# FFN second projection: weight block sums formed on chip beside the first products, parked in DRAM tiles and read back later, with a new modulation load rate

A Trainium2 kernel in Tile, reviewed for correctness before it was run.

## The reference

~~~python
import math, functools
import jax, jax.numpy as jnp
from jax import lax
import numpy as np
D_MODEL = 1024
BATCH = 1
SEQ = 512
DEPTH = 2
D_FF = ((8 * D_MODEL // 3 + 127) // 128) * 128
FFN_HALF = 0.5
N_SUB = 3
ML_HEADS = 4
ML_QK = D_MODEL // 2
ML_V = D_MODEL
ML_DK = ML_QK // ML_HEADS
ML_DV = ML_V // ML_HEADS
ML_CHUNK = 64
ML_IN = 2 * ML_QK + 2 * ML_V + 2 * ML_HEADS
MB_EXPAND = 2
MB_DI = MB_EXPAND * D_MODEL
MB_HEADDIM = 64
MB_HEADS = MB_DI // MB_HEADDIM
MB_GROUPS = 4
MB_HPG = MB_HEADS // MB_GROUPS
MB_STATE = 128
MB_CONV = 4
MB_CHUNK = 128
MB_CONV_DIM = MB_DI + 2 * MB_GROUPS * MB_STATE
MB_IN = 2 * MB_DI + 2 * MB_GROUPS * MB_STATE + MB_HEADS
N_MLSTM_LAYERS = (DEPTH + 1) // 2
N_MAMBA_LAYERS = DEPTH // 2
EPS = 1e-6
kernel_name = "hybrid_mlstm_mamba2_macaron_adaln"
def rms_norm(x, g):
    xf = x.astype(jnp.float32)
    y = xf * lax.rsqrt(jnp.mean(xf * xf, axis=-1, keepdims=True) + EPS)
    return (y * g.astype(jnp.float32)).astype(x.dtype)
def _to_chunks(t, L):
    B, S = t.shape[:2]
    return jnp.moveaxis(t.reshape(B, S // L, L, *t.shape[2:]), 1, 0)
def _mlstm_chunk(carry, xs):
    C, n, m = carry
    q, k, v, ig, lf = xs
    L = q.shape[2]
    causal = jnp.tril(jnp.ones((L, L), dtype=bool))
    b = jnp.cumsum(lf, axis=-1)
    log_d = jnp.where(causal, b[..., :, None] - b[..., None, :] + ig[..., None, :], -jnp.inf)
    m_inter = b + m[..., None]
    m_t = jnp.maximum(jnp.max(log_d, axis=-1), m_inter)
    s = jnp.einsum('bhtd,bhsd->bhts', q, k) * jnp.exp(log_d - m_t[..., None])
    inter = jnp.exp(m_inter - m_t)
    num = jnp.einsum('bhts,bhsv->bhtv', s, v) + inter[..., None] * jnp.einsum('bhtd,bhdv->bhtv', q, C)
    den = jnp.sum(s, axis=-1) + inter * jnp.einsum('bhtd,bhd->bht', q, n)
    h = num / jnp.maximum(jnp.abs(den), jnp.exp(-m_t))[..., None]
    b_last = b[..., -1]
    log_w = b_last[..., None] - b + ig
    m_new = jnp.maximum(b_last + m, jnp.max(log_w, axis=-1))
    w = jnp.exp(log_w - m_new[..., None])
    decay = jnp.exp(b_last + m - m_new)
    C_new = decay[..., None, None] * C + jnp.einsum('bhs,bhsd,bhsv->bhdv', w, k, v)
    n_new = decay[..., None] * n + jnp.einsum('bhs,bhsd->bhd', w, k)
    return (C_new, n_new, m_new), h
def mlstm_mixer(h, w_in, b_gate, norm_w, w_out):
    B, S, _ = h.shape
    proj = h @ w_in
    q, k, v, o, gates = jnp.split(proj, [ML_QK, 2 * ML_QK, 2 * ML_QK + ML_V, 2 * ML_QK + 2 * ML_V], axis=-1)
    f32 = jnp.float32
    q = q.reshape(B, S, ML_HEADS, ML_DK).astype(f32)
    k = k.reshape(B, S, ML_HEADS, ML_DK).astype(f32) * (ML_DK ** -0.5)
    v = v.reshape(B, S, ML_HEADS, ML_DV).astype(f32)
    gates = gates.astype(f32) + b_gate.astype(f32)
    ig, fg = jnp.split(gates, 2, axis=-1)
    lf = jax.nn.log_sigmoid(fg)
    xs = tuple(jnp.swapaxes(_to_chunks(t, ML_CHUNK), 2, 3) for t in (q, k, v, ig, lf))
    carry0 = (jnp.zeros((B, ML_HEADS, ML_DK, ML_DV), f32),
              jnp.zeros((B, ML_HEADS, ML_DK), f32),
              jnp.zeros((B, ML_HEADS), f32))
    _, hs = lax.scan(_mlstm_chunk, carry0, xs)
    hs = jnp.moveaxis(jnp.swapaxes(hs, 2, 3), 0, 1).reshape(B, S, ML_HEADS, ML_DV)
    hs = hs * lax.rsqrt(jnp.mean(hs * hs, axis=-1, keepdims=True) + EPS)
    hs = hs.reshape(B, S, ML_V) * norm_w.astype(f32) * jax.nn.sigmoid(o.astype(f32))
    return hs.astype(h.dtype) @ w_out
def _ssd_chunk(state, xs, A):
    x, dt, Bc, Cc = xs
    Q = x.shape[1]
    causal = jnp.tril(jnp.ones((Q, Q), dtype=bool))
    a = jnp.cumsum(dt * A, axis=1)
    seg = jnp.where(causal[None, :, :, None, None], a[:, :, None] - a[:, None, :], -jnp.inf)
    w = jnp.einsum('btgn,bsgn->btsg', Cc, Bc)[..., None] * jnp.exp(seg) * dt[:, None]
    y = (jnp.einsum('btsgh,bsghp->btghp', w, x)
         + jnp.exp(a)[..., None] * jnp.einsum('btgn,bghpn->btghp', Cc, state))
    a_last = a[:, -1]
    ws = jnp.exp(a_last[:, None] - a) * dt
    state_new = (jnp.exp(a_last)[..., None, None] * state
                 + jnp.einsum('bsgn,bsgh,bsghp->bghpn', Bc, ws, x))
    return state_new, y
def mamba2_mixer(h, w_in, conv_w, conv_b, dt_bias, A_log, D_skip, norm_w, w_out):
    B, S, _ = h.shape
    f32 = jnp.float32
    proj = h @ w_in
    z, xbc, dt = jnp.split(proj, [MB_DI, MB_DI + MB_CONV_DIM], axis=-1)
    xbc = lax.conv_general_dilated(xbc, conv_w[:, None, :].astype(xbc.dtype), window_strides=(1,),
                                   padding=[(MB_CONV - 1, 0)], dimension_numbers=('NWC', 'WIO', 'NWC'),
                                   feature_group_count=MB_CONV_DIM)
    xbc = jax.nn.silu((xbc + conv_b).astype(f32))
    xs, Bm, Cm = jnp.split(xbc, [MB_DI, MB_DI + MB_GROUPS * MB_STATE], axis=-1)
    xs = xs.reshape(B, S, MB_GROUPS, MB_HPG, MB_HEADDIM)
    Bm = Bm.reshape(B, S, MB_GROUPS, MB_STATE)
    Cm = Cm.reshape(B, S, MB_GROUPS, MB_STATE)
    dt = jax.nn.softplus(dt.astype(f32) + dt_bias.astype(f32)).reshape(B, S, MB_GROUPS, MB_HPG)
    A = -jnp.exp(A_log.astype(f32)).reshape(MB_GROUPS, MB_HPG)
    chunks = tuple(_to_chunks(t, MB_CHUNK) for t in (xs, dt, Bm, Cm))
    state0 = jnp.zeros((B, MB_GROUPS, MB_HPG, MB_HEADDIM, MB_STATE), f32)
    _, ys = lax.scan(functools.partial(_ssd_chunk, A=A), state0, chunks)
    y = jnp.moveaxis(ys, 0, 1).reshape(B, S, MB_GROUPS, MB_HPG, MB_HEADDIM)
    y = y + D_skip.astype(f32).reshape(MB_GROUPS, MB_HPG)[..., None] * xs
    y = y.reshape(B, S, MB_DI) * jax.nn.silu(z.astype(f32))
    y = y.reshape(B, S, MB_GROUPS, MB_DI // MB_GROUPS)
    y = y * lax.rsqrt(jnp.mean(y * y, axis=-1, keepdims=True) + EPS)
    y = y.reshape(B, S, MB_DI) * norm_w.astype(f32)
    return y.astype(h.dtype) @ w_out
def swiglu(h, w1, w3, w2):
    return (jax.nn.silu(h @ w1) * (h @ w3)) @ w2
def sublayer(x, fn, g_pre, g_post, shift, scale, gate, weight):
    hmod = rms_norm(x, g_pre) * (1 + scale[:, None, :]) + shift[:, None, :]
    y = rms_norm(fn(hmod), g_post)
    return x + weight * gate[:, None, :] * y
def setup_inputs(seed: int = 0) -> dict:
    key = jax.random.key(seed)
    ks = jax.random.split(key, 24)
    D = D_MODEL
    nrm = lambda k, shape, fan_in: jax.random.normal(k, shape, jnp.float32) * (fan_in ** -0.5)
    u_dt = jax.random.uniform(ks[17], (N_MAMBA_LAYERS, MB_HEADS), jnp.float32)
    dt0 = jnp.exp(u_dt * (math.log(0.1) - math.log(1e-3)) + math.log(1e-3))
    ig_b = 0.5 * jax.random.normal(ks[12], (N_MLSTM_LAYERS, ML_HEADS), jnp.float32)
    fg_b = 3.0 + 3.0 * jax.random.uniform(ks[13], (N_MLSTM_LAYERS, ML_HEADS), jnp.float32)
    return {
        "x": jax.random.normal(ks[0], (BATCH, SEQ, D), jnp.float32),
        "c": jax.random.normal(ks[1], (BATCH, D), jnp.float32),
        "ada_w": 0.5 * nrm(ks[2], (DEPTH, D, 3 * N_SUB * D), D),
        "ada_b": 0.02 * jax.random.normal(ks[3], (DEPTH, 3 * N_SUB * D), jnp.float32),
        "norm_pre": 1.0 + 0.1 * jax.random.normal(ks[4], (DEPTH, N_SUB, D), jnp.float32),
        "norm_post": 1.0 + 0.1 * jax.random.normal(ks[5], (DEPTH, N_SUB, D), jnp.float32),
        "ffn_w1": nrm(ks[6], (DEPTH, 2, D, D_FF), D),
        "ffn_w3": nrm(ks[7], (DEPTH, 2, D, D_FF), D),
        "ffn_w2": nrm(ks[8], (DEPTH, 2, D_FF, D), D_FF),
        "ml_w_in": nrm(ks[9], (N_MLSTM_LAYERS, D, ML_IN), D),
        "ml_b_gate": jnp.concatenate([ig_b, fg_b], axis=-1),
        "ml_norm_w": 1.0 + 0.1 * jax.random.normal(ks[10], (N_MLSTM_LAYERS, ML_V), jnp.float32),
        "ml_w_out": nrm(ks[11], (N_MLSTM_LAYERS, ML_V, D), ML_V),
        "mb_w_in": nrm(ks[14], (N_MAMBA_LAYERS, D, MB_IN), D),
        "mb_conv_w": nrm(ks[15], (N_MAMBA_LAYERS, MB_CONV, MB_CONV_DIM), MB_CONV),
        "mb_conv_b": 0.02 * jax.random.normal(ks[16], (N_MAMBA_LAYERS, MB_CONV_DIM), jnp.float32),
        "mb_dt_bias": dt0 + jnp.log(-jnp.expm1(-dt0)),
        "mb_A_log": jnp.log(jax.random.uniform(ks[18], (N_MAMBA_LAYERS, MB_HEADS), jnp.float32, 1.0, 16.0)),
        "mb_D": 1.0 + 0.1 * jax.random.normal(ks[19], (N_MAMBA_LAYERS, MB_HEADS), jnp.float32),
        "mb_norm_w": 1.0 + 0.1 * jax.random.normal(ks[20], (N_MAMBA_LAYERS, MB_DI), jnp.float32),
        "mb_w_out": nrm(ks[21], (N_MAMBA_LAYERS, MB_DI, D), MB_DI),
    }
def reference(x, c, ada_w, ada_b, norm_pre, norm_post, ffn_w1, ffn_w3, ffn_w2,
              ml_w_in, ml_b_gate, ml_norm_w, ml_w_out,
              mb_w_in, mb_conv_w, mb_conv_b, mb_dt_bias, mb_A_log, mb_D, mb_norm_w, mb_w_out):
    B = x.shape[0]
    c_act = jax.nn.silu(c)
    for i in range(DEPTH):
        mod = (c_act @ ada_w[i] + ada_b[i]).reshape(B, N_SUB, 3, D_MODEL)
        j = i // 2
        if i % 2 == 0:
            mixer = lambda h, j=j: mlstm_mixer(h, ml_w_in[j], ml_b_gate[j], ml_norm_w[j], ml_w_out[j])
        else:
            mixer = lambda h, j=j: mamba2_mixer(h, mb_w_in[j], mb_conv_w[j], mb_conv_b[j], mb_dt_bias[j],
                                                mb_A_log[j], mb_D[j], mb_norm_w[j], mb_w_out[j])
        fns = (lambda h, i=i: swiglu(h, ffn_w1[i, 0], ffn_w3[i, 0], ffn_w2[i, 0]),
               mixer,
               lambda h, i=i: swiglu(h, ffn_w1[i, 1], ffn_w3[i, 1], ffn_w2[i, 1]))
        weights = (FFN_HALF, 1.0, FFN_HALF)
        for s in range(N_SUB):
            x = sublayer(x, fns[s], norm_pre[i, s], norm_post[i, s],
                         mod[:, s, 0], mod[:, s, 1], mod[:, s, 2], weights[s])
    return x
_drawn_inputs = setup_inputs
def setup_inputs(seed=0):
    import zlib
    import numpy as np
    out = dict(_drawn_inputs(seed))
    spreads = {}
    factors = {'mb_conv_b': 8.0, 'mb_D': 2.941}
    for name, (base, spread) in spreads.items():
        noise = np.random.default_rng([zlib.crc32(name.encode()), seed]).standard_normal(out[name].shape)
        drawn = base * np.exp(spread * noise) if base else spread * noise
        out[name] = __import__('jax').numpy.asarray(drawn.astype(out[name].dtype))
    for name, factor in factors.items():
        out[name] = (out[name] * factor).astype(out[name].dtype)
    return out
~~~

## The kernel before

This version passed the check below.

Parts that the change does not touch are left out, as marked.

~~~python
from contextlib import ExitStack, nullcontext
from itertools import chain
import concourse.bass as bass
import concourse.tile as tile
from concourse import mybir
from concourse.masks import make_identity
from concourse._compat import with_exitstack
F32 = mybir.dt.float32
F32R = mybir.dt.float32r
BF16 = mybir.dt.bfloat16
AF = mybir.ActivationFunctionType
ALU = mybir.AluOpType
P = 128
T = 512
D = 1024
ND = D // P
FF = 2816
NF = FF // P
NSUB = 3
DEPTH = 2
EPS = 1e-6
FULL = (0, T)
HA = (0, T // 2)
HB = (T // 2, T)
NT = T // P
LOG1P = [1.0, -0.49999892711639404, 0.33329710364341736, -0.24951615929603577,
         0.1966327428817749, -0.1526966691017151, 0.10543623566627502,
         -0.05637361481785774, 0.019542528316378593, -0.0031760570127516985]
HELD = 3
F_STAG = 4
KQ_STAG = 4
WOUT_0 = 3
WOUT_M = 5
START_W = (0,1,2)
HM_ACT = (1,)
START_R = (0,0,1,1,2,2,2,2)
START_L = 3
START_D = 2
START_M = 2
START_N = 2
START_A = 1
START_X = (2,3)
START_S = 4
N_SLOTS = 52
ADA_END = 20
ADA_R = (2.8,3,3,2)
@with_exitstack
def trunk(ctx: ExitStack, tc: tile.TileContext, i: dict, out: bass.AP):
    nc = tc.nc
    pool = lambda name, bufs=1, **k: ctx.enter_context(tc.tile_pool(name=name, bufs=bufs, **k))
    const = pool("const")
    xp = pool("xp")
    hmp = pool("hmp", 16)
    ygp = pool("ygp", 4)
    slp = pool("slp")
    rawp = pool("rawp", 4)
    whp = pool("whp", 3)
    wlp = pool("wlp", 3)
    accp = pool("accp", 1)
    smallp = pool("smallp", 4)
    mm = pool("mm", space=bass.MemoryType.PSUM)
    aux = pool("aux", space=bass.MemoryType.PSUM)
    act = nc.scalar.activation
    tt = nc.vector.tensor_tensor
    ts = nc.vector.tensor_scalar
    stt = nc.vector.scalar_tensor_tensor
    matmul = nc.tensor.matmul
    class Slots:
        def __init__(self, pl, tag, n):
            self.pl, self.tag = pl, tag
            self.free_, self.used = list(range(n)), {}
        def get(self, dt, name, cols=T):
            k = self.free_.pop(0)
            t = self.pl.tile([P, cols], dt, tag=f"{self.tag}{k}", name=name)
            self.used[id(t)] = (k, t)
            return t
        def free(self, *tiles):
            for t in tiles:
                self.free_.append(self.used.pop(id(t))[0])
# ... lines 80 to 84 left out
    def ps_mm(k=None):
        if k is None:
            k = mm_turn[mm_next[0] % len(mm_turn)]
            mm_next[0] += 1
        return mm.tile([P, T], F32, tag=f"mm{k}", name="mm")
    def ps_aux():
        return banks.get(F32, "aux")
    done_ps = banks.free
    def ps_ada():
        if banks.free_:
            ps = ps_aux()
            return ps, lambda: done_ps(ps)
        return ps_mm(), lambda: None
    def load_const(name):
        ap = i[name]
        t = const.tile(list(ap.shape), F32, name="c_" + name)
        nc.sync.dma_start(t, ap)
        return t
    c_in = load_const("c")
    x = []
    for t in range(NT):
        x.append(xp.tile([P, D], F32, name=f"x{t}"))
    ada_b = load_const("ada_b")
    n_pre = load_const("norm_pre")
    eps_t = const.tile([P, 1], F32, name="eps_t")
    nc.vector.memset(eps_t, EPS)
    ones = const.tile([P, P], F32, name="ones")
    nc.vector.memset(ones, 1.0)
    ident = const.tile([P, P], F32, name="ident")
    make_identity(nc, ident)
    ones_b = const.tile([P, 1], BF16, name="ones_b")
    nc.vector.memset(ones_b, 1.0)
    ones_r = const.tile([P, P], F32R, name="ones_r")
    nc.gpsimd.tensor_copy(ones_r, ones)
    mask = const.tile([P, T], F32, name="mask")
    nc.gpsimd.memset(mask, 1.0)
    mask_v = mask.rearrange("p (c t) -> p c t", t=P)
    nc.gpsimd.affine_select(out=mask_v, in_=mask_v, compare_op=ALU.is_ge, fill=0.0, base=0,
                            pattern=[[0, 4], [1, P]], channel_multiplier=-1)
    csil = const.tile([P, ND], F32, name="csil")
    act(csil, c_in, AF.Silu)
    def unit(src, n=1024, hold=False, soon=True):
        raw = rawp.tile([P, 1024], F32, tag="raw", name="raw")
        nc.sync.dma_start(raw[:, :n], src)
        if hold:
            step = T
            his = [slot(F32R, "wh") for _ in range(-(-n // T))]
            los = [slot(F32R, "wl") for _ in range(-(-n // T))]
        else:
            step = 1024
            his = [whp.tile([P, 1024], F32R, tag="wh", name="wh")]
            los = [wlp.tile([P, 1024], F32R, tag="wl", name="wl")]
        with tc.high_priority() if soon else nullcontext():
            for q, (hi, lo) in enumerate(zip(his, los)):
                a, b = q * step, min(q * step + step, n)
                act(hi[:, :b - a], raw[:, a:b], AF.Copy)
                tt(lo[:, :b - a], raw[:, a:b], hi[:, :b - a].bitcast(F32), ALU.subtract)
        def part(a, w):
            q = a // step
            c = slice(a - q * step, a - q * step + w)
            return his[q][:, c], los[q][:, c]
        part.tiles = his + los if hold else []
        return part
    def mm3(ps, stat, mov, first, last):
        matmul(ps, stat[0], mov[0], start=first, stop=False)
        matmul(ps, stat[0], mov[1], start=False, stop=False)
        matmul(ps, stat[1], mov[0], start=False, stop=last)
    def split(dst_h, dst_l, src):
        act(dst_h, src, AF.Copy)
        tt(dst_l, src, dst_h.bitcast(F32), ALU.subtract)
    A, SH, G = {}, {}, {}
    adaq, ready = [], []
    def ada_kind(l, s, kind):
        st = {}
        def step(kc):
            raw = rawp.tile([P, 1024], F32, tag="raw", name="raw")
            nc.sync.dma_start(raw, i["ada_w"][l * 9 + s * 3 + kind - 2, kc])
            if kc == 0:
                st["acc"] = accp.tile([P, 1024], F32, tag="acc", name="acc")
                ts(st["acc"], raw, csil[:, 0:1], None, ALU.mult)
            else:
                stt(st["acc"], raw, csil[:, kc:kc + 1], st["acc"], ALU.mult, ALU.add)
            if kc == ND - 1:
                acc = st["acc"]
                if kind == 2:
                    parts = []
                    for c in range(2):
                        parts.append((slot(F32R, "adah"), slot(F32R, "adal")))
                        split(*parts[c], acc[:, c * T:(c + 1) * T])
                    ready.append(lambda: gate_rows(parts))
                else:
                    parts = [slot(BF16, "adas", 1024) for _ in range(3)]
                    act(parts[0], acc, AF.Copy)
                    tt(acc, acc, parts[0], ALU.subtract)
                    act(parts[1], acc, AF.Copy)
                    tt(parts[2], acc, parts[1], ALU.subtract)
                    ready.append(lambda: columns(parts))
        def columns(parts):
            ps, done = ps_ada()
# ... lines 184 to 188 left out
            r = const.tile([P, ND], F32, name=f"mod{l}{s}{kind}")
# ... lines 190 to 192 left out
            if kind == 0:
                SH[l, s] = r
            else:
                stt(r, r, 1.0, n_pre[:, n0:n0 + ND], ALU.add, ALU.mult)
                A[l, s] = r
        def gate_rows(parts):
            G[l, s] = []
            for c in range(2):
                rows = []
                for name in ("gate_b", "norm_post"):
                    rows.append(slot(name="row"))
                    nc.sync.dma_start(rows[-1], i[name][l * 3 + s:l * 3 + s + 1, c * T:(c + 1) * T].to_broadcast([P, T]))
                ps, done = ps_ada()
                for q, t in enumerate(parts[c]):
                    matmul(ps, ones_r, t, start=q == 0, stop=q == 1)
                g = slot(name="grow")
                tt(g, ps, rows[0], ALU.add)
                stt(g, g, 0.5 if s != 1 else 1.0, rows[1], ALU.mult, ALU.mult)
                G[l, s].append(g)
                free(*rows, *parts[c])
                done()
        for kc in range(ND):
            adaq.append(lambda kc=kc: step(kc))
    def settle():
        while ready:
            ready.pop(0)()
    def pump(n, ended=True):
        if ended:
            settle()
        for _ in range(min(n, len(adaq))):
            adaq.pop(0)()
    for l in range(DEPTH):
        for s in range(NSUB):
            for kind in (1, 0, 2)[0 if l or s else 2:]:
                ada_kind(l, s, kind)
    def newton(out, r0, v):
        tt(v, v, r0, ALU.mult)
        tt(v, v, r0, ALU.mult)
        stt(out, v, 1.5, r0, ALU.add, ALU.mult)
    def ones_mm(ps, src):
        h, l = slot(F32R, "sh"), slot(F32R, "sl")
# ... lines 234 to 237 left out
    def rstat(src, scale):
        ps = ps_aux()
        ones_mm(ps, src)
        v = slot(name="v")
# ... lines 242 to 247 left out
    def rcol(ss, more=None):
        st = smallp.tile([P, 4], F32, tag="rc", name="rc")
        r0, v, w, r = (st[:, q:q + 1] for q in range(4))
        if more is not None:
            ts(r, ss, more, 1.0 / D, ALU.add, ALU.mult)
        else:
            ts(r, ss, 1.0 / D, None, ALU.mult)
        act(r0, r, AF.Abs_reciprocal_sqrt, bias=eps_t)
        ts(v, r, EPS, -0.5, ALU.add, ALU.mult)
        ts(w, v, r0, r0, ALU.mult, ALU.mult)
        ts(r, w, 1.5, r0, ALU.add, ALU.mult)
        return r
    def sq_add(ss, src):
        if ss is None:
            ss = slot(name="ss")
            act(ss, src, AF.Square)
# ... lines 264 to 269 left out
    class Pre:
        def __init__(self, l, s):
            self.l, self.s = l, s
            self.hm = [[hmp.tile([P, T], F32R, tag="hm", name="hm") for _ in range(ND)] for _ in range(2)]
            self.pt = None
        def tok(self, t, scr):
            st = smallp.tile([P, 2], F32, tag="st", name="st")
# ... lines 277 to 279 left out
            if t % 2 == 0:
                self.pt = [ps_aux() for _ in range(ND // 2)]
            for d in range(ND):
                o = (d % 2) * 256 + (t % 2) * P
                nc.tensor.transpose(self.pt[d // 2][:, o:o + P], scr[:, d * P:(d + 1) * P], ident)
            if t % 2:
                self.half(HB if t == 3 else HA)
        def half(self, sl):
            a, b = sl
            for d in range(ND):
                src = self.pt[d // 2][:, (d % 2) * 256:(d % 2) * 256 + 256]
                A_, S_ = A[self.l, self.s][:, d:d + 1], SH[self.l, self.s][:, d:d + 1]
                v = slot(name="hv")
                if d % 4 in HM_ACT:
                    act(v[:, :256], src, AF.Identity, scale=A_, bias=S_)
                else:
                    ts(v[:, :256], src, A_, S_, ALU.mult, ALU.add)
                act(self.hm[0][d][:, a:b], src, AF.Identity, scale=A_, bias=S_)
                tt(self.hm[1][d][:, a:b], v[:, :256], self.hm[0][d][:, a:b].bitcast(F32), ALU.subtract)
                free(v)
            done_ps(*self.pt)
    raw0 = {}
    def load_first(kind, d):
        raw0[kind, d] = [slot(name="a0") for _ in range(2)]
        for q, t in enumerate(raw0[kind, d]):
            o = d * D + q * T
            nc.sync.dma_start(t, i["ada_0"][kind, :, o:o + T])
    blk = lambda t, kc: t[:, kc * P:(kc + 1) * P]
    def dot(raws, v):
        acc = slot(name="acc0")
# ... lines 310 to 318 left out
    def new_yg():
        return [ygp.tile([P, D], F32, tag="yg", name="yg") for _ in range(NT)]
    class Start(Pre):
# ... lines 322 to 324 left out
        def tok(self, t, scr):
            st = smallp.tile([P, 2], F32, tag="st", name="st")
# ... lines 327 to 329 left out
            self.diag.append(const.tile([P, P], F32, name=f"diag{t}"))
            ts(self.diag[t], ident, r, None, ALU.mult)
        def scaled(self, t, scr):
            n = START_N * P
            if t in START_X:
                act(scr[:, n:], x[t][:, n:], AF.Copy, scale=self.r[t])
            else:
                ts(scr[:, n:], x[t][:, n:], self.r[t], None, ALU.mult)
        def scale(self, d):
            load_first(1, d)
            self.acc[d] = dot(raw0.pop((1, d)), csil)
        def chunk(self, d, xn):
            ps = ps_aux()
            ds = slice(d * P, (d + 1) * P)
            for t in range(NT):
                if d < START_N:
                    matmul(ps[:, t * P:(t + 1) * P], x[t][:, ds], self.diag[t], start=True, stop=True)
                else:
                    nc.tensor.transpose(ps[:, t * P:(t + 1) * P], xn[t][:, ds], ident)
            dot_end(self.acc[d], d)
            A_ = A[0, 0][:, d:d + 1]
# ... lines 351 to 353 left out
            act(v, ps, AF.Copy, scale=A_)
            tt(self.hm[1][d], v, self.hm[0][d].bitcast(F32), ALU.subtract)
            self.v.append(v)
            done_ps(ps)
        def shift(self, d):
            S_ = SH[0, 0][:, d:d + 1]
            tt(S_, mod0[:, ND + d:ND + d + 1], ada_b[:, d:d + 1], ALU.add)
            act(self.hm[0][d], self.v[d], AF.Identity, bias=S_)
            stt(self.hm[1][d], self.v[d], S_, self.hm[0][d].bitcast(F32), ALU.add, ALU.subtract)
            free(self.v[d])
    class Post:
        def __init__(self, l, s, nxt=None, yg=None):
            settle()
            self.yg = yg or new_yg()
            self.nxt = nxt
            self.pre = None
            self.ssq = smallp.tile([P, 2 * NT], F32, tag="ssq", name="ssq")
            self.grow = G[l, s]
        def evac(self, t, c, src):
            q = slot(name="sq")
            cs = slice(c * T, (c + 1) * T)
            act(q, src, AF.Square, accum_out=self.ssq[:, 2 * t + c:2 * t + c + 1])
            tt(self.yg[t][:, cs], src, self.grow[c], ALU.mult)
            free(q)
        def finish(self, t):
            r = rcol(self.ssq[:, 2 * t:2 * t + 1], self.ssq[:, 2 * t + 1:2 * t + 2])
            if t == NT - 1:
                free(*self.grow)
            if self.nxt is None:
                for c in range(2):
                    cs = slice(c * T, (c + 1) * T)
                    stt(x[t][:, cs], self.yg[t][:, cs], r, x[t][:, cs], ALU.mult, ALU.add)
                    nc.sync.dma_start(out[t, :, cs], x[t][:, cs])
                return
            stt(x[t], self.yg[t], r, x[t], ALU.mult, ALU.add)
            if self.pre is None:
                self.pre = Pre(*self.nxt)
            self.pre.tok(t, self.yg[t])
    def proj(ps, wt, hm, sl):
        a, b = sl
        for k in range(ND):
            mm3(ps[:, a:b], wt(k * P, P), (hm[0][k][:, a:b], hm[1][k][:, a:b]), k == 0, k == ND - 1)
    def out_main(y, units, acts, first, last):
        n = len(units)
        for u, src in enumerate(units):
            wt = unit(src)
            for e in range(2):
                ah, al = acts[2 * u + e]
                for t in range(NT):
                    c = slice(t * P, (t + 1) * P)
                    mm3(y[t], (ah[:, c], al[:, c]), wt(e * T, T), first and u == 0 and e == 0,
                        last and u == n - 1 and e == 1)
    def out_tail(ys, groups, first, done):
        held = [[unit(src, hold=True) for src in units] for units, _ in groups]
        for t in range(NT):
            c = slice(t * P, (t + 1) * P)
            for q, ((units, acts), wts) in enumerate(zip(groups, held)):
                p = ys[q][t]()
                n = len(acts)
                for k, (ah, al) in enumerate(acts):
                    mm3(p, (ah[:, c], al[:, c]), wts[k // 2]((k % 2) * T, T), first and k == 0, k == n - 1)
                    if t == NT - 1:
                        if k % 2:
                            free(*wts[k // 2].tiles)
                        if q == len(groups) - 1:
                            free(ah, al)
                done(t, p)
    def out_proj(units, acts, tail, post):
        n = len(acts) // 2
        y = [ps_aux() for _ in range(NT)]
        out_main(y, [units[0, u] for u in range(n)], acts, True, True)
        for t in range(NT):
            post.evac(t, 0, y[t])
            done_ps(y[t])
        y = [ps_mm() for _ in range(NT)]
        m = n - tail
        out_main(y, [units[1, u] for u in range(m)], acts[:2 * m], True, False)
        for a in acts[:2 * m]:
            free(*a)
        def done(t, p):
            post.evac(t, 1, p)
            post.finish(t)
        out_tail([[lambda t=t: y[t] for t in range(NT)]],
                 [([units[1, u] for u in range(m, n)], acts[2 * m:])], m == 0, done)
    class Ffn:
        def __init__(self, l, h):
            self.l, self.h, self.sub = l, h, 2 * h
            self.w, self.raw, self.s, self.half = {}, {}, {}, {}
            self.kept, self.pairs, self.pending, self.m, self.n_done = {}, [], [], None, 0
        def weights(self, f, hold=False):
            self.w[f] = [unit(i["w13"][self.l, self.h, f, q], hold=hold, soon=not hold) for q in range(2)]
        def weights_kept(self, f):
            kept, self.w[f] = [], []
            for q in range(2):
                kept.append([slot(name="w0") for _ in range(2)])
                for c, t in enumerate(kept[q]):
                    nc.sync.dma_start(t, i["w13"][self.l, self.h, f, q, :, c * T:(c + 1) * T])
                if f:
                    his, los = tiles = [[slot(F32R, "wk") for _ in range(2)] for _ in range(2)]
                else:
                    tiles = [[]]
                    his, los = ([t[:, :T], t[:, T:]] for t in (whp.tile([P, 1024], F32R, tag="wh", name="wh"),
                                                               wlp.tile([P, 1024], F32R, tag="wl", name="wl")))
                for c in range(2):
                    split(his[c], los[c], kept[q][c])
                part = lambda a, w, his=his, los=los: tuple(t[a // T][:, a % T:a % T + w] for t in (his, los))
                part.tiles = sum(tiles, [])
                self.w[f].append(part)
            return kept
        def early(self, k, hm, ps):
            for f, p in enumerate(ps):
                for q in range(2):
                    mm3(p[q], self.w[f][q](k * P, P), (hm[0][k], hm[1][k]), k == 0, k == ND - 1)
                    if k == ND - 1:
                        s = slot(name="s")
                        act(s, p[q], AF.Copy)
                        self.raw.setdefault(f, []).append(s)
                        free(*self.w[f][q].tiles)
        def late(self, f, q, kept):
            col = 2 * ND + 2 * f + q
            b = const.tile([P, 1], F32, name=f"late{f}{q}")
            dot_end(dot(kept, SH[0, 0]), col)
            nc.vector.tensor_copy(b, mod0[:, col:col + 1])
            s0, s1 = self.raw[f]
            if q == 0:
                act(s0, s0, AF.Silu, bias=b)
# ... lines 480 to 483 left out
        def tile_in(self, f, sl, hm, p=None, go=True):
            a, b = sl
            if f not in self.w:
                self.weights(f)
            p = p or [ps_mm(), ps_mm()]
            for q in range(2):
                proj(p[q], self.w[f][q], hm, sl)
            if f not in self.half:
                self.half[f] = slot(name="s")
            s = self.half[f]
# ... lines 494 to 510 left out
        def factors(self, j):
            s0, s1 = self.s.pop(2 * j), self.s.pop(2 * j + 1)
            H = T // 2
            lo, hi = slice(0, H), slice(H, T)
            raw = ygp.tile([P, D], F32, tag="yg", name="traw")
            tt(raw[:, :T], s0, s1, ALU.subtract)
            tt(raw[:, T:T + H], s0[:, lo], s1[:, hi], ALU.subtract)
            tt(s0[:, hi], s0[:, hi], s0[:, lo], ALU.subtract)
            tt(s1[:, lo], s1[:, lo], s1[:, hi], ALU.subtract)
            th = ygp.tile([P, D], F32R, tag="yg", name="th")
            tl = ygp.tile([P, D], F32R, tag="yg", name="tl")
            early = {}
            for n, (m, src) in enumerate(((1, raw[:, T:T + H]), (7, s1[:, lo]), (5, raw[:, lo]))):
                c = slice(n * H, n * H + H)
                split(th[:, c], tl[:, c], src)
                early[m] = th[:, c], tl[:, c]
            self.kept[j] = kept = {}
            for (ma, a), (mb, b) in (((3, s0[:, lo]), (4, s1[:, hi])), ((6, s0[:, hi]), (2, raw[:, hi]))):
                kh, kl = slot(F32R, "kh"), slot(F32R, "kl")
                split(kh[:, lo], kl[:, lo], a)
                split(kh[:, hi], kl[:, hi], b)
                kept[ma], kept[mb] = (kh[:, lo], kl[:, lo]), (kh[:, hi], kl[:, hi])
                kept[f"{ma}{mb}"] = kh, kl
            free(s0, s1)
            self.pending.append((j, early))
        def product(self, ps, a, b, first, last):
            for t in range(2):
                c = slice(t * P, (t + 1) * P)
                mm3(ps[t], (a[0][:, c], a[1][:, c]), b, first, last)
        def halves(self, raw, n=2 * T):
            wh = whp.tile([P, 1024], F32R, tag="wh", name="wh")
            wl = wlp.tile([P, 1024], F32R, tag="wl", name="wl")
            split(wh[:, :n], wl[:, :n], raw[:, :n])
            return [(wh[:, k * T:k * T + T], wl[:, k * T:k * T + T]) for k in range(n // T)]
        def flush(self):
            while self.pending:
                j, a = self.pending.pop(0)
                if self.m is None:
                    self.m = {1: [ps_aux(), ps_aux()], 5: [ps_aux(), ps_aux()], 7: [ps_mm(2), ps_mm(3)]}
                r0, r1 = self.blocks((0, None), [j]), self.blocks((1, 1), [j])
                with tc.high_priority():
                    b5, = self.halves(r1, T)
                    tt(r0[:, :T], r0[:, :T], r1[:, :T], ALU.subtract)
                    tt(r0[:, T:], r0[:, T:], r1[:, :T], ALU.add)
                    b1, b7 = self.halves(r0)
                n = self.n_done
                self.n_done += 1
                for m, b in ((5, b5), (1, b1), (7, b7)):
                    self.product(self.m[m], a[m], b, n == 0, n == NF // 2 - 1)
                settle()
        def first(self, hm):
            for f in range(F_STAG):
                self.weights(f, f > 0)
            for f in range(F_STAG):
                self.tile_in(f, HA, hm)
            for f in range(F_STAG):
                self.tile_in(f, HB, hm, go=False)
            mm_turn[:] = [0, 1]
        def rest(self, hm, start, rate):
            for f in range(start, NF):
                self.tile_in(f, FULL, hm)
                if f < ADA_END:
                    pump(int((f - start + 1) * rate) - int((f - start) * rate), False)
        def blocks(self, k, js, plus=None):
            raw = rawp.tile([P, 1024], F32, tag="raw", name="raw")
            if k[1] is None:
                nc.sync.dma_start(raw, i["w2"][self.l, self.h, k[0], js[0]])
                return raw
            part = lambda c, e: i["w2"][self.l, self.h, c, js[0]:js[-1] + 1, :, e * T:e * T + T].rearrange("j p t -> p j t")
            dst = raw[:, :len(js) * T].rearrange("p (j t) -> p j t", t=T)
            nc.sync.dma_start(dst, part(*k))
            if plus is not None:
                nc.gpsimd.dma_start(dst, part(*plus), accum_op=ALU.add)
            return raw
        def sums(self, ps, m, k, plus, js):
            raw = self.blocks(k, js, plus)
            with tc.high_priority():
                bs = self.halves(raw, len(js) * T)
            for j, b in zip(js, bs):
                self.product(ps, self.kept[j][m], b, j == 0, j == NF // 2 - 1)
        def hold(self, k, js, plus=None):
            raw, held = self.blocks(k, js, plus), []
            for e in range(len(js)):
                held.append((slot(F32R, "bh"), slot(F32R, "bl")))
                split(*held[e], raw[:, e * T:e * T + T])
            return held
        def outp(self, nxt):
            n = NF // 2
            groups = [range(j, min(j + 2, n)) for j in range(0, n, 2)]
            lo, hi = slice(0, T), slice(T, D)
            m3 = [ps_mm(0), ps_mm(1)]
            for js in groups[:3]:
                self.sums(m3, 3, (1, 0), (1, 1), js)
            while self.pairs or self.pending:
                self.step()
            post = Post(self.l, self.sub, nxt)
            m, yg = self.m, post.yg
            for t in range(2):
                act(yg[2 + t][:, hi], m[1][t], AF.Copy)
                act(yg[t][:, hi], m[5][t], AF.Copy)
                tt(yg[t][:, lo], yg[2 + t][:, hi], m[7][t], ALU.add)
                tt(yg[t][:, lo], yg[t][:, lo], yg[t][:, hi], ALU.add)
            done_ps(*m[1], *m[5])
            for js in groups[3:]:
                self.sums(m3, 3, (1, 0), (1, 1), js)
            for t in range(2):
                tt(yg[t][:, hi], m3[t], yg[t][:, hi], ALU.subtract)
                tt(yg[2 + t][:, hi], yg[2 + t][:, hi], m3[t], ALU.add)
                post.evac(t, 1, yg[t][:, hi])
            m4, held = [ps_aux(), ps_aux()], []
            for js in groups:
                self.sums(m4, 4, (0, 1), (0, 0), js)
                for j in js:
                    free(*self.kept[j]["34"])
                held += self.hold((1, 0), js, (0, 0))
            for t in range(2):
                tt(yg[t][:, lo], yg[t][:, lo], m4[t], ALU.add)
                act(yg[2 + t][:, lo], m4[t], AF.Copy)
            done_ps(*m4)
            for t in range(2):
                post.evac(t, 0, yg[t][:, lo])
                post.finish(t)
            m6 = [ps_mm(2), ps_mm(3)]
            for j in range(n):
                self.product(m6, self.kept[j][6], held[j], j == 0, j == n - 1)
                free(*held[j])
            for t in range(2):
                tt(yg[2 + t][:, hi], yg[2 + t][:, hi], m6[t], ALU.add)
            m2, held = [ps_mm(0), ps_mm(1)], {}
            for js in groups[:-HELD]:
                self.sums(m2, 2, (0, 0), None, js)
                for j in js:
                    free(*self.kept[j]["62"])
            for js in groups[-HELD:]:
                held.update(zip(js, self.hold((0, 0), js)))
            for t in range(2):
                c = slice(t * P, (t + 1) * P)
                for j in held:
                    ah, al = self.kept[j][2]
                    mm3(m2[t], (ah[:, c], al[:, c]), held[j], False, j == n - 1)
                    if t:
                        free(*self.kept[j]["62"], *held[j])
                u = 2 + t
                tt(yg[u][:, lo], yg[u][:, lo], m2[t], ALU.add)
                post.evac(u, 0, yg[u][:, lo])
                tt(yg[u][:, hi], yg[u][:, hi], m2[t], ALU.subtract)
                post.evac(u, 1, yg[u][:, hi])
                post.finish(u)
            mm_turn[:] = [0, 1, 2, 3]
            return post
    def softplus_tail(x, bias, n):
        te, ta = slot(name="e"), slot(name="lacc")
        e, acc = te[:n], ta[:n]
        act(e, x, AF.Abs, bias=bias)
        act(e, e, AF.Exp, scale=-1.0)
        ts(acc, e, LOG1P[-1], None, ALU.mult)
        for c in LOG1P[-2::-1]:
            stt(acc, acc, c, e, ALU.add, ALU.mult)
        free(te)
        return ta
    class Rows:
        def __init__(self, name, src):
            n = src.shape[0]
            self.got = {}
            self.ap = tc.dram_tile([n, T], F32, name=name)
            nc.sync.dma_start(self.ap, src)
        def load(self, key):
            if key in self.got:
                return
            t = slot(name="bc")
            w = P // len(key)
            for q, h in enumerate(key):
                nc.sync.dma_start(t[q * w:(q + 1) * w], self.ap[h:h + 1, :].to_broadcast([w, T]))
            self.got[key] = t
        def take(self, key):
            self.load(key)
            return self.got.pop(key)
    class Mlstm:
# ... lines 689 to 691 left out
        def gates(self, sl, hm):
# ... lines 693 to 699 left out
            act(self.fg[0:32, a:b], ps[32:64, a:b], AF.Copy)
        def kq(self, j, sl, hm, hold=False):
            a, b = sl
            dst = self.k if j < 4 else self.q
            if j % 4 not in dst:
                dst[j % 4] = slot(name="kq")
                self.w[j] = unit(i["ml_wkq"][j], hold=hold, soon=not hold)
            ps = ps_mm()
            proj(ps, self.w[j], hm, sl)
            act(dst[j % 4][:, a:b], ps[:, a:b], AF.Copy, scale=P ** -0.5 if j < 4 else 1.0)
            if b == T:
                free(*self.w[j].tiles)
# ... lines 712 to 719 left out
        def rows(self):
            ig, fg = self.ig[0:32], self.fg[0:32]
            acc = softplus_tail(fg, ml_bf, 32)
            ts(fg, fg, ml_bf, 0.0, ALU.add, ALU.min)
            tt(fg, fg, acc[0:32], ALU.subtract)
            tb = slot(name="b")
            b, row_ones = tb[0:32], acc[0:32]
            nc.gpsimd.memset(row_ones, 1.0)
            nc.vector.tensor_tensor_scan(b, row_ones, fg, 0.0, ALU.mult, ALU.add)
            free(acc)
            tt(ig, ig, b, ALU.subtract)
            m = fg
            nc.vector.tensor_tensor_scan(m, ig, ig, 0.0, ALU.max, ALU.max)
            ts(m, m, -1.0, None, ALU.mult)
            tt(b, m, b, ALU.subtract)
            self.nM = Rows("ml_nM", m[0:4])
            act(b, b, AF.Exp)
            self.em = Rows("ml_em", b[0:4])
            ps = ps_aux()
            for c in range(4):
                nc.tensor.transpose(ps[:, c * 32:(c + 1) * 32], ig[:, c * P:(c + 1) * P], ident[0:32, 0:32])
            self.naT = const.tile([P, P], F32, name="ml_naT")
# ... lines 742 to 758 left out
        def head(self, h):
# ... lines 760 to 762 left out
            for c in range(4):
                t = slot(name="st")
                act(t[:, c * P:], pm[:, c * P:], AF.Relu, scale=-1.0, bias=self.naT[:, c * 32 + h:c * 32 + h + 1])
                act(t[:, c * P:], t[:, c * P:], AF.Exp, scale=-1.0)
                nc.gpsimd.affine_select(out=t[:, c * P:(c + 1) * P], in_=t[:, c * P:(c + 1) * P], compare_op=ALU.is_ge,
                                        fill=0.0, base=0, pattern=[[1, P]], channel_multiplier=-1)
                st.append(t)
# ... lines 770 to 774 left out
            for c in range(4):
                ps = ps_aux()
                matmul(ps[:, c * P:], k[:, c * P:(c + 1) * P], q[:, c * P:], start=True, stop=True)
                tt(st[c][:, c * P:], ps[:, c * P:], st[c][:, c * P:], ALU.mult)
                done_ps(ps)
            free(k, q)
            yield
            sums = slot(name="sums")
            act(sums[:, :P], st[0][:, :P], AF.Copy)
            tt(sums[:, P:], st[0][:, P:], st[1][:, P:], ALU.add)
            for c in (2, 3):
                tt(sums[:, c * P:], sums[:, c * P:], st[c][:, c * P:], ALU.add)
            den, num = ps_aux(), [ps_aux(), ps_aux()]
            for j in range(2):
                for c in range(4):
                    o = (c % 2) * 256 + j * P
                    matmul(num[j][:, c * P:], vt[c // 2][:, o:o + P], st[c][:, c * P:], start=c == 0, stop=c == 3)
            ones_mm(den, sums)
            free(sums)
            free(*st, *vt)
            stt(em, den, -1.0, em, ALU.mult, ALU.max)
# ... lines 796 to 827 left out
    class Mamba:
# ... lines 829 to 838 left out
        def rows(self):
# ... lines 840 to 843 left out
            row_mask = acc[0:32]
            nc.gpsimd.memset(row_mask, 1.0)
            nc.gpsimd.memset(row_mask[:, 0:T:P], 0.0)
            ta, tw = slot(name="a"), slot(name="ws")
            a, w = ta[0:32], tw[0:32]
# ... lines 849 to 852 left out
            al = const.tile([32, 4], F32, name="al")
# ... lines 854 to 857 left out
            el = const.tile([32, 4], F32, name="el")
            act(el, al, AF.Exp)
            ed = const.tile([32, P], F32, name="ed")
            for c in range(4):
                ts(ed[:, c * 32:(c + 1) * 32], ident[0:32, 0:32], el[:, c:c + 1], None, ALU.mult)
            ps = ps_aux()
            matmul(ps[:, :P], ones[0:32, :], ed, start=True, stop=True)
            for q, src in enumerate((a, dt, w)):
# ... lines 866 to 873 left out
            free(self.dtr, ta, tw)
        def z(self, g, j, sl, hm, hold=False):
            a, b = sl
            if a == 0:
                self.gz[g, j] = slot(name="gz")
                self.w["z", g, j] = unit(i["mb_wz"][g * 4 + j], hold=hold, soon=not hold)
            ps = ps_mm()
            proj(ps, self.w["z", g, j], hm, sl)
# ... lines 882 to 887 left out
        def conv(self, ch, hm, ps=None):
            if ps is None:
                ps = ps_mm()
                proj(ps, unit(i["mb_wx"][ch]), hm, FULL)
# ... lines 892 to 931 left out
        def ssm(self, g):
# ... lines 933 to 976 left out
            for j in range(4):
                yp, ws = ps_aux(), []
                for e in range(2):
# ... lines 980 to 995 left out
                    if e == 0:
                        yield
                def part(c, e):
                    hh = 2 * j + e
                    return matmul(yp[e * 64:(e + 1) * 64, c * P:(c + 1) * P], xdt[c][:, hh * 64:(hh + 1) * 64],
# ... lines 1001 to 1087 left out
    A[0, 0], SH[0, 0] = (const.tile([P, ND], F32, name=f"mod00{q}") for q in range(2))
    ab1 = const.tile([P, ND], F32, name="ab1")
# ... lines 1090 to 1245 left out
def kernel(**inputs):
# ... lines 1247 to 1251 left out
    for name, a in _layout(inputs).items():
        arrays[f"in_{name}"] = a
        aps[name] = nc.dram_tensor(f"in_{name}", a.shape, mybir.dt.from_np(a.dtype), kind="ExternalInput").ap()
    out = nc.dram_tensor("out_x", (NT, P, D), F32, kind="ExternalOutput").ap()
# ... lines 1256 to 1260 left out
~~~

## The change

The second FFN matmul uses a seven-product block scheme whose right-hand factors are sums of blocks of `w2`. The old code rebuilt three of those sums in `outp` by loading one block and accumulating another onto it by DMA. The new code loads each pair's four blocks once in `flush`, forms the sums for products 3, 4 and 6 on VectorE, and stores them to DRAM tiles in groups of two. `outp` then needs one plain load per group, product 6 no longer needs held slots, and `ADA_R` is lowered to make room for the added traffic in the first phase.

~~~diff
--- before.py
+++ after.py
@@ -42,9 +42,9 @@
 START_X = (2,3)
 START_S = 4
 N_SLOTS = 52
 ADA_END = 20
-ADA_R = (2.8,3,3,2)
+ADA_R = (2.6,2.25,2.25,1)
 @with_exitstack
 def trunk(ctx: ExitStack, tc: tile.TileContext, i: dict, out: bass.AP):
     nc = tc.nc
     pool = lambda name, bufs=1, **k: ctx.enter_context(tc.tile_pool(name=name, bufs=bufs, **k))
@@ -439,8 +439,9 @@
         def __init__(self, l, h):
             self.l, self.h, self.sub = l, h, 2 * h
             self.w, self.raw, self.s, self.half = {}, {}, {}, {}
             self.kept, self.pairs, self.pending, self.m, self.n_done = {}, [], [], None, 0
+            self.pre = {}
         def weights(self, f, hold=False):
             self.w[f] = [unit(i["w13"][self.l, self.h, f, q], hold=hold, soon=not hold) for q in range(2)]
         def weights_kept(self, f):
             kept, self.w[f] = [], []
@@ -546,14 +547,24 @@
             while self.pending:
                 j, a = self.pending.pop(0)
                 if self.m is None:
                     self.m = {1: [ps_aux(), ps_aux()], 5: [ps_aux(), ps_aux()], 7: [ps_mm(2), ps_mm(3)]}
-                r0, r1 = self.blocks((0, None), [j]), self.blocks((1, 1), [j])
+                r0, r1 = self.blocks(0, j), self.blocks(1, j)
+                u, v = slot(name="u"), slot(name="v")
+                lo, hi = slice(0, T), slice(T, 2 * T)
                 with tc.high_priority():
-                    b5, = self.halves(r1, T)
-                    tt(r0[:, :T], r0[:, :T], r1[:, :T], ALU.subtract)
-                    tt(r0[:, T:], r0[:, T:], r1[:, :T], ALU.add)
+                    b5, = self.halves(r1[:, hi], T)
+                    tt(u, r0[:, lo], r1[:, lo], ALU.add)
+                    tt(v, r0[:, lo], r0[:, hi], ALU.add)
+                    tt(r0[:, lo], r0[:, lo], r1[:, hi], ALU.subtract)
+                    tt(r0[:, hi], r0[:, hi], r1[:, hi], ALU.add)
                     b1, b7 = self.halves(r0)
+                tt(r1[:, lo], r1[:, lo], r1[:, hi], ALU.add)
+                for m, src in ((3, r1[:, lo]), (4, v), (6, u)):
+                    if j % 2 == 0:
+                        self.pre[m, j // 2] = tc.dram_tile([2, P, T], F32, name=f"w2s{self.l}{self.h}{m}{j // 2}")
+                    nc.gpsimd.dma_start(self.pre[m, j // 2][j % 2], src)
+                free(u, v)
                 n = self.n_done
                 self.n_done += 1
                 for m, b in ((5, b5), (1, b1), (7, b7)):
                     self.product(self.m[m], a[m], b, n == 0, n == NF // 2 - 1)
@@ -570,27 +581,28 @@
             for f in range(start, NF):
                 self.tile_in(f, FULL, hm)
                 if f < ADA_END:
                     pump(int((f - start + 1) * rate) - int((f - start) * rate), False)
-        def blocks(self, k, js, plus=None):
+        def blocks(self, c, j):
             raw = rawp.tile([P, 1024], F32, tag="raw", name="raw")
-            if k[1] is None:
-                nc.sync.dma_start(raw, i["w2"][self.l, self.h, k[0], js[0]])
-                return raw
-            part = lambda c, e: i["w2"][self.l, self.h, c, js[0]:js[-1] + 1, :, e * T:e * T + T].rearrange("j p t -> p j t")
-            dst = raw[:, :len(js) * T].rearrange("p (j t) -> p j t", t=T)
-            nc.sync.dma_start(dst, part(*k))
-            if plus is not None:
-                nc.gpsimd.dma_start(dst, part(*plus), accum_op=ALU.add)
+            nc.sync.dma_start(raw, i["w2"][self.l, self.h, c, j])
             return raw
-        def sums(self, ps, m, k, plus, js):
-            raw = self.blocks(k, js, plus)
+        def behind(self, m, js):
+            raw = rawp.tile([P, 1024], F32, tag="raw", name="raw")
+            if m == 2:
+                src = i["w2"][self.l, self.h, 0, js[0]:js[-1] + 1, :, :T]
+            else:
+                src = self.pre[m, js[0] // 2][:len(js)]
+            nc.sync.dma_start(raw[:, :len(js) * T].rearrange("p (j t) -> p j t", t=T), src.rearrange("j p t -> p j t"))
+            return raw
+        def sums(self, ps, m, js):
+            raw = self.behind(m, js)
             with tc.high_priority():
                 bs = self.halves(raw, len(js) * T)
             for j, b in zip(js, bs):
                 self.product(ps, self.kept[j][m], b, j == 0, j == NF // 2 - 1)
-        def hold(self, k, js, plus=None):
-            raw, held = self.blocks(k, js, plus), []
+        def hold(self, m, js):
+            raw, held = self.behind(m, js), []
             for e in range(len(js)):
                 held.append((slot(F32R, "bh"), slot(F32R, "bl")))
                 split(*held[e], raw[:, e * T:e * T + T])
             return held
@@ -599,9 +611,9 @@
             groups = [range(j, min(j + 2, n)) for j in range(0, n, 2)]
             lo, hi = slice(0, T), slice(T, D)
             m3 = [ps_mm(0), ps_mm(1)]
             for js in groups[:3]:
-                self.sums(m3, 3, (1, 0), (1, 1), js)
+                self.sums(m3, 3, js)
             while self.pairs or self.pending:
                 self.step()
             post = Post(self.l, self.sub, nxt)
             m, yg = self.m, post.yg
@@ -611,39 +623,37 @@
                 tt(yg[t][:, lo], yg[2 + t][:, hi], m[7][t], ALU.add)
                 tt(yg[t][:, lo], yg[t][:, lo], yg[t][:, hi], ALU.add)
             done_ps(*m[1], *m[5])
             for js in groups[3:]:
-                self.sums(m3, 3, (1, 0), (1, 1), js)
+                self.sums(m3, 3, js)
             for t in range(2):
                 tt(yg[t][:, hi], m3[t], yg[t][:, hi], ALU.subtract)
                 tt(yg[2 + t][:, hi], yg[2 + t][:, hi], m3[t], ALU.add)
                 post.evac(t, 1, yg[t][:, hi])
-            m4, held = [ps_aux(), ps_aux()], []
+            m4 = [ps_aux(), ps_aux()]
             for js in groups:
-                self.sums(m4, 4, (0, 1), (0, 0), js)
+                self.sums(m4, 4, js)
                 for j in js:
                     free(*self.kept[j]["34"])
-                held += self.hold((1, 0), js, (0, 0))
             for t in range(2):
                 tt(yg[t][:, lo], yg[t][:, lo], m4[t], ALU.add)
                 act(yg[2 + t][:, lo], m4[t], AF.Copy)
             done_ps(*m4)
             for t in range(2):
                 post.evac(t, 0, yg[t][:, lo])
                 post.finish(t)
             m6 = [ps_mm(2), ps_mm(3)]
-            for j in range(n):
-                self.product(m6, self.kept[j][6], held[j], j == 0, j == n - 1)
-                free(*held[j])
+            for js in groups:
+                self.sums(m6, 6, js)
             for t in range(2):
                 tt(yg[2 + t][:, hi], yg[2 + t][:, hi], m6[t], ALU.add)
             m2, held = [ps_mm(0), ps_mm(1)], {}
             for js in groups[:-HELD]:
-                self.sums(m2, 2, (0, 0), None, js)
+                self.sums(m2, 2, js)
                 for j in js:
                     free(*self.kept[j]["62"])
             for js in groups[-HELD:]:
-                held.update(zip(js, self.hold((0, 0), js)))
+                held.update(zip(js, self.hold(2, js)))
             for t in range(2):
                 c = slice(t * P, (t + 1) * P)
                 for j in held:
                     ah, al = self.kept[j][2]
~~~

## The check

The check is the build for the chip, then a run in the instruction-level simulator with its race detector on. The run must end, and the outputs must be finite and agree with the reference within bounds. The ways it can end:

A. it passes
B. a data race: two accesses to the same memory (SBUF, PSUM or DRAM) that nothing orders, a PSUM bank conflict among them
C. a semaphore race: a wait that different increments can meet, or an increment or clear that is not ordered with a wait and can change what the wait sees
D. deadlock or hang: instructions wait on each other for ever, whether the build finds the cycle, the simulator stops, or the run times out
E. NaN or inf turns up in an output or on the way
F. wrong values: finite, but they differ from the reference by more than the check allows
G. a read of memory that was never written or still holds another tile's data, or an access out of bounds
H. the build refuses the kernel: no space, an operand or instruction that the hardware rules do not allow, or a check of the builder such as low-precision accumulation
I. the chip stops the program with an error

## The review, before the run

**Algebra.** `blocks(c, j)` loads a whole row, so `r0` holds blocks (0,0) and (0,1), and `r1` holds (1,0) and (1,1).
- The old factors were (1,0)+(1,1) for product 3, (0,1)+(0,0) for 4, (1,0)+(0,0) for 6 and (0,0) for 2.
- The new ones are `r1[lo] + r1[hi]`, `v = r0[lo] + r0[hi]`, `u = r0[lo] + r1[lo]`, and a direct load of `w2[..., 0, ..., :T]`. All four match.
- `u` and `v` are written before `r0` is changed in place, and `r1[lo]` is changed only after `u` has read it. `b5` comes from `r1[:, hi]`, the old (1,1) block.
- The sums stay fp32, so the numerics do not move.

**DRAM tiles.** The writers are `nc.gpsimd.dma_start(self.pre[m, j // 2][j % 2], src)`. The reader is `nc.sync.dma_start` in `behind`. The Trainium skill's "DMA: Bandwidth & Descriptors" says only a completion wait orders a dependent DMA. These are tracked tiles from `tc.dram_tile`, the same facility that `Rows` writes and then reads, so the wait is generated. Names carry l, h, m and group, so none collide. With 11 pairs, the last group writes only row 0 and reads `[:len(js)]`, which is `[:1]`. The unwritten row 1 is never read.

**Order of pairs.** The DRAM tile is created only `if j % 2 == 0`, so an odd pair flushed before its even partner would give a KeyError while the kernel is traced. Most FFNs produce pairs in ascending order. In the first FFN the early tiles finish through `late`, and `n_done` rather than `j` drives the start flag, so the order there may differ. A late pair 0 after pair 2 is harmless. Pair 1 before pair 0 is not. The lines that queue pairs are left out.

**Presence at `outp`.** `groups[:3]` read pairs 0 to 5 before the last `step` calls. `kept` already had to exist there. `pre` also needs each of those pairs flushed, and in ascending order only the last pairs should still be pending.

**SBUF slots (52).** `flush` now takes two more, `u` and `v`.
- At pair 10, `kept` holds 44. With three live gates (6 slots) the total is 52, which just fits; with two it is 50.
- In mid-phase, say 40 kept, one `s`, four gate parts and G gate slots, `u` and `v` reach 47+G. The old `settle` in the same flush already reaches 48+G, so this adds no peak there.
- In `outp` the 22 held slots for product 6 are gone.

**Raw, wh and wl buffers.** `flush` still takes two raw tiles and two wh/wl pairs. All accessors, the store of `r1[lo]` included, are traced before the next raw tile, so four raw buffers cannot cycle. `free(u, v)` comes before the stores finish, but the next tile of that tag waits for the DMA's release.

**PSUM.** `m6` reuses mm2 and mm3 after `m[7]` is read. `sums(m6, 6, js)` starts at j == 0 and stops at j == 10, one chain per bank. The `m4` and `m2` chains are unchanged.

**Modulation schedule.** There are 16 kinds of 8 steps, 128 in all. With `start` 4, the new rates give 41+36+36+16 = 129; the old gave 44+48+48+32 = 172. `SH[0,2]` needs 48 steps by the end of the first mixer, so that mixer must pump at least 7, against 4 before. `pump`'s default `ended=True` suggests the mixers do pump. Later deadlines (72, 96, 120, 128) then hold. Work may also move into the second mixer, where gate rows would briefly need slots. Those lines are not shown.

**DMA rules.** The gpsimd stores neither cast nor accumulate, run from SBUF to DRAM, and write each element once. The read's partition dimension comes first after the rearrange.

**Least trust:** the `j % 2 == 0` creation under the first FFN's pair order, then the modulation deadlines and slot counts in the mixers. All of these would fail while the kernel is built.

Chances: A 0.76, B 0.04, C 0.01, D 0.04, E 0.01, F 0.02, G 0.02, H 0.09, I 0.01.

Forecast: A

## The result

The version passed the check. It also gave the right result on a Trainium2 chip.

## Which parts matter

Each of these was run through the same check:

- the change without its part at lines 46 to 46 (from `ADA_R = (2.8,3,3,2)`) of the kernel before: passed the check
- the change without its part at lines 443 to 556 (from `def weights(self, f, hold=False):`) of the kernel before: was refused by the build ("ValueError: Slice must be None, int, slice, DynSlice, or RuntimeValue /   line 502, in tile_in: self.step() /   line 508, in step: self.flush()")

## Why

The change computes three right-hand factors once, parks them in DRAM and reads them back in `outp`. It passed the check and gave the right result on the chip.

**The factors are the same.** The row loads put blocks (0,0) and (0,1) in `r0`, and (1,0) and (1,1) in `r1`.
- Product 3 gets `tt(r1[:, lo], r1[:, lo], r1[:, hi], ALU.add)`, which is (1,0)+(1,1).
- Product 4 gets `v`, which is (0,0)+(0,1). Product 6 gets `u`, which is (0,0)+(1,0).
- Product 2 still loads (0,0).

The old calls to `sums` and `hold` named the same pairs. Trace order matters because `r0` and `r1` are updated in place: `u` and `v` stand before the subtraction into `r0[:, lo]`, and `u` reads `r1[:, lo]` before it is overwritten. Tracing `u` after either update would give finite wrong values (not run).

**The DRAM round trip is ordered.** The store is `nc.gpsimd.dma_start(self.pre[m, j // 2][j % 2], src)` and the load in `behind` is `nc.sync.dma_start`. The Trainium skill's "DMA: Bandwidth & Descriptors" page says nothing but a completion semaphore orders one DMA after another. The destination is a `tc.dram_tile`, as in `Rows`, so accesses are tracked and the wait is generated. The race detector found nothing.

**Nothing unwritten is read.** There are 11 pairs, so the last group has one. `[:len(js)]` reads one row there; reading both would touch a row that is never stored (not run).

**Every tile exists in time.** A group's tile is made only `if j % 2 == 0`, and `groups[:3]` read pairs 0 to 5 before the last `step` calls. An odd pair flushed before its even partner, or a group whose even pair was still pending, would raise a KeyError while the kernel is traced. An odd pair still pending after its even partner was flushed would raise no KeyError: the group's tile would exist, and the load would read a row not yet stored (not run). The pass shows that none of these happens. The refused partial run shows `tile_in` reaching `flush` through `step`, so pairs are already flushed during the first projection.

**Buffers in flight stay whole.** `free(u, v)` only returns the slot numbers. The next tile of that tag still waits until the stores have read the old one. `r1` is likewise held by its store, and a flush takes two of four raw buffers.

**Slots.** Pair 10 has 44 kept slots, plus `u` and `v`, plus at most six gate slots on the review's count: 52 of 52. One more slot taken there would pop from an empty list. No run measured the true peak.

**PSUM.** `m6` takes mm2 and mm3 after `m[7]` has been read. Its chain starts at j 0 and stops at j 10 in each of two banks, as before.

**What the partial runs decide.** With the old `ADA_R` the version also passes, so the lower rates are not needed for correctness. Without the `flush` part (and `self.pre = {}`) the build refuses, because the old call `self.blocks((0, None), [j])` meets the new `def blocks(self, c, j)` and a tuple becomes an index. That shows the signature and its callers must change together; it tests neither the DRAM ordering nor the algebra alone.

**Not settled.** The mixers' pumping is in lines left out. No speed is shown for either version.

## On a chip

The chip run is given and was right, so the result does not rest on the simulator alone. The DRAM round trip crosses two issuing queues that the chip does not order (the Trainium skill, "DMA: Bandwidth & Descriptors"), so it rests on the generated completion wait. One right run agrees with that wait being present but does not by itself prove it.

## The review in hindsight

The forecast was right. Two steps decided it: matching each new factor against the old block pairs in trace order, and noting that the stores and loads meet in a tracked DRAM tile, so that the wait between the two queues is generated. The `[:len(js)]` read of the odd last group was also closed with numbers.

The place named as least trusted, the creation under `j % 2 == 0`, was a fair choice, since the lines that queue pairs are left out. The pass shows that the order holds.

One step was weaker than it reads. The totals 41, 36, 36 and 16 assume `start` is 4 in every FFN, and `start` is not visible. The run with the old `ADA_R` passes as well, so correctness needed neither set of rates, though the review was right to count the deadlines.

## What to carry to other kernels

When a sum moves from an accumulating DMA to on-chip adds with in-place updates, write out each factor as block pairs and check that every operand is read before it is overwritten. When data is parked in DRAM by one queue and fetched by another, find what makes the second DMA wait for the first one's completion, because queues give no order. For grouped buffers, check the odd last group, that each group's tile is created before its first use, and that each row read from it has been stored by then. When a helper's signature changes, check every caller: in the partial run here a leftover old call was refused by the build.
